# A change to a kernel

A Trainium2 kernel in raw Bass. Each change is traced through the code before it is run; then its result is given, and at the end why.

## The inputs

From the reference program:

~~~python
D_MODEL = 1024
BATCH = 1
SEQ = 256
DEPTH = 2
DEC_BATCH = 8
DEC_SEQ = 1
PAST_LEN = 2048
PAGE_SIZE = 128
N_EVEN = (DEPTH + 1) // 2
N_ODD = DEPTH // 2
MIX_A = D_MODEL // 2
MIX_B = D_MODEL - MIX_A
HG_HEAD_DIM = 128
HG_HEADS = MIX_A // HG_HEAD_DIM
GDN_HEAD_DIM = 128
GDN_HEADS = MIX_B // GDN_HEAD_DIM
GDN_CONV = 4
POOL_WINDOWS = (2, 4, 8, 16)
POOL_GROUPS = len(POOL_WINDOWS)
POOL_GROUP_DIM = D_MODEL // POOL_GROUPS
POOL_BUF = max(POOL_WINDOWS) - 1
D_FF = ((8 * D_MODEL // 3 + 127) // 128) * 128
IN_EVEN = 4 * MIX_A + 4 * MIX_B + 2 * GDN_HEADS
HG_CHUNK = 32
GDN_CHUNK = 64
EPS = 1e-6
kernel_name = 'hybrid_hgrn2_gdn_pool_decoder_step'
~~~

The reference program's inputs, by name, type and shape:

~~~text
x_prompt: float32 [1, 256, 1024]
x_sample: float32 [8, 1, 1024]
state_hgrn: float32 [1, 8, 4, 128, 128]
state_gdn: float32 [1, 8, 4, 128, 128]
state_gdn_conv: float32 [1, 8, 3, 1536]
state_pool: float32 [1, 8, 15, 1024]
hgrn_lb: float32 [1, 512]
w_in_even: float32 [1, 1024, 4104]
hgrn_norm_w: float32 [1, 128]
gdn_conv_w: float32 [1, 4, 1536]
gdn_a_log: float32 [1, 4]
gdn_dt_bias: float32 [1, 4]
gdn_norm_w: float32 [1, 128]
w_out_even: float32 [1, 1024, 1024]
pool_w_in: float32 [1, 1024, 1024]
pool_w_group: float32 [1, 4, 256, 256]
pool_scale: float32 [1, 1024]
norm_ffn1: float32 [2, 1024]
ffn1_w_gate: float32 [2, 1024, 2816]
ffn1_w_up: float32 [2, 1024, 2816]
ffn1_w_down: float32 [2, 2816, 1024]
norm_mix: float32 [2, 1024]
norm_ffn2: float32 [2, 1024]
ffn2_w_gate: float32 [2, 1024, 2816]
ffn2_w_up: float32 [2, 1024, 2816]
ffn2_w_down: float32 [2, 2816, 1024]
final_norm: float32 [1024]
~~~

## The kernel

This version passes the check below. Parts that the changes do not touch are left out, as marked.

~~~python
from contextlib import ExitStack
import numpy as np
import concourse.bass as bass
from concourse import mybir
F32 = mybir.dt.float32
F32R = mybir.dt.float32r
BF16 = mybir.dt.bfloat16
U16 = mybir.dt.uint16
ALU = mybir.AluOpType
ACT = mybir.ActivationFunctionType
P = 128
EPS = 1e-6
PROMPT, NSAMP = 256, 8
TOK = PROMPT + NSAMP
CH = PROMPT // P
D, DFF = 1024, 2816
KD, KF = D // P, DFF // P
BLK = 256
NB = DFF // BLK
HEADS, DH = 4, 128
# ... lines 21 to 24 left out
WINDOWS = (2, 4, 8, 16)
PBUF = max(WINDOWS) - 1
# ... lines 27 to 33 stand in the diff
GROUPS = (3, 2, 1, 0)
ORDER5 = (6, 7, 4, 5, 2, 3, 0, 1)
SUMB = (7, 5, 7, 7, 0, 2, 0)
POOLED = (5, 7, 8, 8, 7, 8, 6)
FFN_SLOTS = NB * 4 + KF
# ... lines 39 to 41 left out
S_PROJ = FFN_SLOTS
S_WOUT = S_PROJ + 32
# ... lines 44 to 47 left out
def build(nc, A, O_):
# ... lines 49 to 56 left out
    with ctx:
# ... lines 58 to 65 left out
        hn = sb("hn", [P, KD, TOK])
# ... lines 67 to 72 left out
        lvl = sb("lvl", [P, 2 * LEVELS + 1, P], BF16)
# ... lines 74 to 79 left out
        with ExitStack() as ffn_space:
            x_hi = sb("x_hi", [P, KD, TOK], F32R, ffn_space)
            x_lo = sb("x_lo", [P, KD, TOK], F32R, ffn_space)
            a_hi = sb("a_hi", [P, KF, TOK], F32R, ffn_space)
            a_lo = sb("a_lo", [P, KF, TOK], F32R, ffn_space)
            sg = sb("sg", [P, 2, TOK], on=ffn_space)
            pr = sb("pr", [P, 2, TOK], on=ffn_space)
        XH = sb("XH", [P, KD * TOK])
        XL = sb("XL", [P, KD * TOK])
        HS1, HS2, TOTS = XL[:, 0:512], XL[:, 512:1024], XL[:, 1024:2048]
        PT = sb("PT", [P, 32, TOK])
        C = sb("C", [P, CT, TOK])
        O = sb("O", [P, KD, TOK])
        DEC = sb("DEC", [P, 8, P])
        AT = sb("AT", [P, 8, P])
# ... lines 95 to 113 left out
        S1 = sb("S1", [P, 4, P])
        S2 = sb("S2", [P, 4, P])
# ... lines 116 to 121 stand in the diff
        SBUFS = sb("SBUFS", [P, 2, NSAMP, P])
        def SV(j):
            if j in (2, 3):
                return O[:, :, :].rearrange("p a t -> p (a t)")[:, (j - 2) * 1088:(j - 2) * 1088 + 1024]\
                    .rearrange("p (b n) -> p b n", n=P)
# ... lines 127 to 132 stand in the diff
        RN2 = sb("RN2", [P, TOK])
        KVH = sb("KVH", [P, 2, 32], F32R)
# ... lines 135 to 142 left out
        SMALL = sb("SMALL", [P, 384])
# ... lines 144 to 147 left out
        ps = ctx.enter_context(nc.psum_tensor("ps", [P, 8, 512], F32))
        psA = ps[:, 4:6, :].rearrange("p b (i n) -> p (b i) n", n=P)
        psC = ps[:, 0:2, :].rearrange("p b (i n) -> p (b i) n", n=P)
# ... lines 151 to 164 left out
        def st(name):
            if name not in stage_sem:
                stage_sem[name] = sem(name)
            return stage_sem[name]
# ... lines 169 to 173 left out
        rstd2 = rstd[:, :].unsqueeze(1).broadcast_to([P, 2, TOK])
        def group_w(half):
            return (DEC, AT)[half][:, :, :].rearrange("p a b -> p (a b)").rearrange("p (a n) -> p a n", n=256)
# ... lines 177 to 191 left out
        def half_cols(flat, l, side):
            return flat.rearrange("p (j two r) -> p j two r", two=2, r=1 << l)[:, :, side, :]
        def span(c):
            return slice(2 * P - 1, P - 1, -1) if c else slice(0, P)
        def tiles(a, l, side):
            return a.rearrange("p h (j two r) -> p h j two r", two=2, r=1 << l)[:, :, :, side, :]
        turned = [(slice(0, P), slice(0, P)), (slice(P, PROMPT), span(1)), (slice(PROMPT, TOK), slice(PROMPT, TOK))]
        def conv_acc(c):
            return (DEC, AT, VN)[c // 4][:, :, :].rearrange("p a b -> p (a b)")[:, c % 4 * PROMPT:(c % 4 + 1) * PROMPT]
# ... lines 201 to 209 left out
        def _(sp):
# ... lines 211 to 214 left out
            def cols(w, half, c0):
                return w[half * 512:(half + 1) * 512, :].rearrange("(k p) n -> p k n", p=P)[:, :, bass.ds(c0, BLK)]
# ... lines 217 to 241 left out
            for n, b in enumerate(PROJ):
                for half in range(2):
                    load4(S_PROJ + 2 * n + half, cols(w_in[0], half, b * BLK))
            for q, (n, half) in enumerate(WO):
                load4(S_WOUT + q, cols(w_out[0], half, n * BLK))
# ... lines 247 to 251 left out
            for half in range(2):
                cols_y = slice(half * 512, (half + 1) * 512)
                for c in range(CH):
                    sp.wait_ge(st(f"y_ok{c}"), half + 1)
                    sp.dma_start(y_prompt[0, c * P:(c + 1) * P, cols_y], PTf[:, c * D + half * 512:c * D + half * 512 + 512])\
# ... lines 257 to 261 left out
        def even_scalar(act, tick, link, norm, root):
            A = nc.scalar
            def slots(lo, hi):
                for q in range(lo, hi):
                    tick(S_PROJ + q)
            def tap0(c0):
                act.wait_ge(p_ready, c0 // 2 + 2 if c0 == 8 else (2 if c0 == 4 else 4))
                for c in range(c0, c0 + 4):
                    w = C_CONV + (CONV - 1) * CT + c
                    ins = A.activation(conv_acc(c), PT[:, 16 + c, 0:PROMPT], ACT.Identity, scale=par[:, w:w + 1])
# ... lines 272 to 276 left out
            A.copy(CB[:, :, :], ps[:, 6, 0:CT * 24].rearrange("p (c r) -> p c r", c=CT)).then_inc(st("conv_hist"), 1)
# ... lines 278 to 280 left out
            A.activation(GB[:, 6, :], GB[:, 7, :], ACT.Sigmoid).then_inc(st("gate_act"), 1)
# ... lines 282 to 291 left out
            for g in range(2):
                for c in range(CH):
# ... lines 294 to 304 stand in the diff
            act.wait_ge(st("cum_mm"), 2)
            A.activation(QE[:, :, :], psA[:, 4:8, :], ACT.Exp)
            A.activation(SMALL[:, 64:68], psA[:, 0:4, P - 1], ACT.Exp)
            A.activation(SMALL[:, 68:72], psA[:, 4:8, 0], ACT.Exp).then_inc(st("ebl"), 1)
            slots(16, 18)
            act.wait_ge(st("ncum"), 1)
            A.activation(SMALL[:, 48:56], SMALL[:, 40:48], ACT.Exp, scale=-1.0).then_inc(st("ebt"), 1)
# ... lines 312 to 314 left out
            A.activation(RN[:, :], ps[:, 7, 0:TOK], ACT.Sqrt, bias=eps[:, 0:1]).then_inc(st("norm_root"), 1)
# ... lines 316 to 319 left out
            A.activation(C[:, 8:12, PROMPT:TOK], C[:, 8:12, PROMPT:TOK], ACT.Silu).then_inc(st("conv_silu"), 1)
            def decay_state(j):
                act.wait_ge(st(f"samp_in{j if j < 6 else j - 6}"), 16 if j < 6 else 32)
                h = j % 4
                for b in range(NSAMP):
                    col = SMALL[:, 96 + 8 * h + b:97 + 8 * h + b] if j < 4 else GG[:, h, PROMPT + b:PROMPT + b + 1]
# ... lines 326 to 332 left out
            act.wait_ge(st("conv"), 2)
            act.wait_ge(st("crow_T"), 1)
# ... lines 335 to 341 stand in the diff
            slots(26, 27)
            act.wait_ge(st("tiles_T"), 1)
            A.copy(VT[:, :, :], psB).then_inc(st("tiles_copied"), 1)
            slots(27, 28)
            A.activation(qpv, qa[:, :, 0:PROMPT], ACT.Silu)
            A.activation(SMALL[:, 224:256].rearrange("p (h b) -> p h b", h=4), qa[:, :, PROMPT:TOK],
# ... lines 348 to 350 left out
            A.copy(READS, ps[:, 6, :]).then_inc(st("read_rows"), 1)
# ... lines 352 to 354 left out
            A.copy(HVT, psD).then_inc(st("tiles_copied"), 1)
            act.wait_ge(st("samp_vn"), 1)
            A.copy(KVH[:, 0, :].rearrange("p (h b) -> p h b", h=4), C[:, 4:8, PROMPT:TOK])
            A.copy(KVH[:, 1, :], WV[:, 0, :]).then_inc(st("kv_hi"), 1)
            slots(31, 32)
            gates = [lambda: A.activation(PT[:, 12:16, :], PT[:, 12:16, :], ACT.Sigmoid),
                     lambda: A.activation(PT[:, 28:32, :], PT[:, 28:32, :], ACT.Silu).then_inc(st("gates"), 1)]
            def read_rows(y):
                act.wait_ge(st("samp_read"), y + 2)
                A.copy(HREADS[y], ps[:, 7, 0:128]).then_inc(st("read_rows"), 1)
            for l in range(1, LEVELS):
# ... lines 366 to 368 left out
                A.copy(X, psX).then_inc(st("inv_xc"), 1)
                if l > 1:
                    act.wait_ge(st("inv_u"), l - 1)
                    for side, bank in ((0, psV), (1, psT)):
                        if l < LEVELS - 1:
                            ins = A.copy(tiles(UP, l, side), tiles(bank, l, side))
                        else:
                            ins = A.copy(U[:, 4 * side:4 * side + 4, :], bank)
# ... lines 377 to 380 left out
                if l == 1:
                    act.wait_ge(st("kv3"), 1)
                    A.copy(KVH[:, 0, :], SMALL[:, 192:224])
                    A.copy(KVH[:, 1, :].rearrange("p (h b) -> p h b", h=4), PT[:, 8:12, PROMPT:TOK])\
                        .then_inc(st("kv_hi"), 1)
                if l == LEVELS - 1:
# ... lines 387 to 397 left out
            A.copy(S1[:, :, :], psA[:, 0:4, :]).then_inc(st("s1"), 1)
            act.wait_ge(st("tiles_T"), 5)
            A.copy(HKT, psC).then_inc(st("tiles_copied"), 1)
            act.wait_ge(st("hs_mm"), 1)
            A.copy(HS1, ps[:, 2, :]).then_inc(st("hs1"), 1)
# ... lines 403 to 405 left out
            A.activation(hn[:, 0:4, 0:PROMPT], psC.rearrange("p (h c) t -> p h (c t)", h=4), ACT.Square)
            act.wait_ge(st("so"), 2)
            A.activation(hn[:, 0:4, PROMPT:TOK], O[:, 0:4, PROMPT:TOK], ACT.Square).then_inc(st("norm_sq"), 1)
            act.wait_ge(st("norm_ss"), 2)
            act.wait_ge(st("qk_n"), 2)
            A.activation(RN[:, 0:HALF], ps[:, 2, 0:HALF], ACT.Sqrt, bias=eps[:, 0:1], scale=1.0 / DH).then_inc(st("norm_root"), 1)
            samples_stored(act, (4, 5))
            def round_o(tiles):
                for k in tiles:
                    act.wait_ge(st("o_norm"), k + 1)
                    A.copy(x_hi[:, k, :], O[:, k, :]).then_inc(st("o_hi"), 1)
# ... lines 417 to 420 left out
            A.activation(hn[:, 4:8, PROMPT:TOK], O[:, 4:8, PROMPT:TOK], ACT.Square).then_inc(st("norm_sq"), 1)
            round_o(range(2, 4))
            act.wait_ge(st("norm_ss"), 3)
            A.activation(RN2[:, 0:HALF], ps[:, 6, 0:HALF], ACT.Sqrt, bias=eps[:, 0:1], scale=1.0 / DH).then_inc(st("norm_root"), 1)
# ... lines 425 to 439 left out
        def _(act):
            chain = [0]
            def link(ins):
                chain[0] += 1
                ins.then_inc(act_chain, 1)
                act.wait_ge(act_chain, chain[0])
            def tick(s, i=None):
                w = s + LEAD
                if w >= TOTAL:
                    return
                if w >= SPL:
                    act.wait_ge(used, v(w - SPL + 1, i, 8))
                act.wait_ge(raw_in[w % RAW], v(16 * (w // RAW + 1), i, 16 * 8 // RAW))
                nc.scalar.copy(w_hi[:, w % SPL, :], raw[:, w % RAW, :]).then_inc(hi_done, 1)
            def square(n, z, d):
                act.wait_ge(x_done, 8 * n + z + 1)
                nc.scalar.activation(hn[:, d, :], x[:, d, :], ACT.Square).then_inc(sq_done, 1)
# ... lines 457 to 475 left out
            def ffn(n):
# ... lines 477 to 482 left out
                def round_a(b, i=None):
                    act.wait_ge(prod_done, v(b + 1, i, 2))
                    f = 2 * (b - b0) if i is None else i * 4 + 2 * (b - b0)
                    nc.scalar.copy(a_hi[:, bass.ds(f, 2), :], pr[:, :, :]).then_inc(ahi_done, 1)
                def blk(b, i=None):
# ... lines 488 to 497 left out
                    if (n, b) == (3, b0):
                        act.wait_ge(st("prow_T"), 1)
                        nc.scalar.copy(PROW, ps[:, 3, 0:256]).then_inc(st("prow"), 1)
# ... lines 501 to 521 left out
            for z in range(1, KD, 2):
                act.wait_ge(x_T, z + 1)
                nc.scalar.copy(x[:, z, :], ps[:, z, 0:TOK]).then_inc(st("x_odd"), 1)
            act.wait_ge(st("par_T"), 1)
            nc.scalar.copy(par[:, 0:C_CONV], ps[:, 0, TOK:TOK + C_CONV]).then_inc(st("par_ok"), 1)
# ... lines 527 to 544 left out
            nc.scalar.copy(par[:, C_CONV:NPAR], ps[:, 4, C_CONV:NPAR]).then_inc(st("par_ok"), 1)
# ... lines 546 to 558 left out
            for half in range(2):
                nc.scalar.activation(PTf[:, half * 512:(half + 1) * 512], ps[:, 2 + half, :], ACT.Identity,
# ... lines 561 to 565 left out
        def even_vector(dve, tick, link, residual, weighted, root_inverse):
            V = nc.vector
            left = [0]
            def evacuate(n):
                while left[0] <= n:
                    evac(left[0])
                    left[0] += 1
            def slots(lo, hi):
                for q in range(lo, hi):
                    if q > 5:
                        evacuate(q // 2 - 1)
                    tick(S_PROJ + q)
            def tap(c0, j):
                back = CONV - 1 - j
                for c in range(c0, c0 + 4):
                    w = C_CONV + j * CT + c
                    acc = conv_acc(c)[:, back:PROMPT]
                    ins = V.scalar_tensor_tensor(acc, PT[:, 16 + c, 0:PROMPT - back], par[:, w:w + 1], acc, ALU.mult,
                                                 ALU.add)
                return ins
            def evac(n):
                dve.wait_ge(used, S_PROJ + 2 * n + 2)
# ... lines 588 to 592 left out
            evacuate(0)
            dve.wait_ge(st("ab_in"), 48)
            V.tensor_tensor(WAB[:, :, 0:8], WAB[:, :, 0:8], par[:, 8:16].unsqueeze(2).broadcast_to([P, KD, 8]), ALU.mult)\
                .then_inc(st("wab"), 1)
            slots(2, 4)
            evacuate(1)
# ... lines 599 to 615 left out
            evacuate(3)
            dve.wait_ge(st("gate_act"), 2)
            link(V.tensor_tensor(GB[:, 2, :], GB[:, 2, :], GB[:, 4, :], ALU.add))
            V.tensor_scalar(GB[:, 5, :], GB[:, 2, :], ab8[:, 2:3], -1.0, ALU.mult, ALU.mult).then_inc(st("gate_rows"), 1)
            slots(8, 9)
# ... lines 621 to 626 stand in the diff
            slots(11, 13)
            dve.wait_ge(st("conv_hist"), 1)
            dve.wait_ge(p_ready, 6)
            def wall(j):
                return par[:, C_CONV + j * CT:C_CONV + (j + 1) * CT].unsqueeze(2).broadcast_to([P, CT, NSAMP])
            cs = C[:, :, PROMPT:TOK]
            hist = CB[:, :, :].rearrange("p c (b r) -> p c b r", r=CONV - 1)
            tmp = SMALL[:, 256:256 + CT * NSAMP].rearrange("p (c b) -> p c b", c=CT)
            link(V.tensor_tensor(cs, PT[:, 16:28, PROMPT:TOK], wall(CONV - 1), ALU.mult))
# ... lines 636 to 644 left out
            for y in range(2):
                ins = V.tensor_tensor(SMALL[0:8, 256 + 32 * y:288 + 32 * y].rearrange("p (h b) -> p h b", h=4),
                                      GB[:, 5 + y, PROMPT:TOK].unsqueeze(1).broadcast_to([8, 4, NSAMP]),
                                      ident[0:8, 4 * y:4 * y + 4].unsqueeze(2).broadcast_to([8, 4, NSAMP]), ALU.mult)
            ins.then_inc(st("gate_rows"), 1)
            slots(13, 14)
            evacuate(6)
# ... lines 652 to 657 left out
            evacuate(7)
            link(tap(8, 1))
            tap(8, 0).then_inc(st("conv"), 1)
            dve.wait_ge(st("gb_tok"), 1)
            tokv = SMALL[:, 0:32].rearrange("p (c y j) -> p c y j", c=2, y=2)
            beta = SMALL[:, 56:64]
            V.tensor_copy(beta.rearrange("p (c h) -> p c h", c=2), tokv[:, :, 1, 4:8])
            link(V.tensor_scalar(SMALL[:, 72:80].rearrange("p (c h) -> p c h", c=2), tokv[:, :, 1, 4:8], -1.0,
                                 None, ALU.mult))
            dve.wait_ge(st("cum_mm"), 1)
            V.tensor_scalar(SMALL[:, 40:48], ps[:, 6, 32:40], -1.0, None, ALU.mult).then_inc(st("ncum"), 1)
# ... lines 669 to 671 left out
            for i in range(8):
                ins = V.tensor_scalar(DEC[:, i, :], psA[:, i, :], SMALL[:, 40 + i:41 + i], 0.0, ALU.add, ALU.min)
# ... lines 674 to 676 left out
            link(V.reciprocal(RN[:, :], RN[:, :]))
            V.tensor_scalar(RN[:, :], RN[:, :], qscale[:, 0:1], None, ALU.mult).then_inc(st("norm_r"), 1)
# ... lines 679 to 685 left out
            V.tensor_copy(SMALL[:, 80:84], DEC[:, 0:4, P - 1])
            link(V.tensor_copy(SMALL[:, 84:88], DEC[:, 4:8, 0]))
            def by_chunk(a):
                return a[:, :, :].rearrange("p (c h) n -> p c h n", c=CH)
            def masks(a):
                return a[:, :, :].unsqueeze(2).broadcast_to([P, CH, 4, P])
# ... lines 692 to 697 left out
            for i in range(8):
                ins = V.scalar_tensor_tensor(AT[:, i, :], psA[:, i, :], SMALL[:, 72 + i:73 + i], AT[:, i, :],
# ... lines 700 to 709 left out
            smp = slice(PROMPT, TOK)
# ... lines 711 to 715 left out
            for bh in range(2):
                for y in range(2):
                    ins = V.tensor_copy(QK4[:, :, bh, :, 2 * bh + y],
                                        C[:, 4 * y:4 * y + 4, PROMPT + 4 * bh:PROMPT + 4 * bh + 4])
# ... lines 720 to 722 left out
            rdq = SMALL[:, 352:384]
            def hbb(ap):
                return ap.rearrange("p h (bh bl) -> p h bh bl", bh=2)
            def kv_parts(y, keys, values):
# ... lines 727 to 731 left out
                V.tensor_copy(k3[:, 0:2, :], hi[:, 0, :].unsqueeze(1).broadcast_to([P, 2, 32]))
                V.tensor_copy(v3[:, 0:3:2, :], hi[:, 1, :].unsqueeze(1).broadcast_to([P, 2, 32]))
                V.tensor_tensor(hb(k3[:, 2, :]), keys, hb(hi[:, 0, :]), ALU.subtract)
                V.tensor_tensor(hb(v3[:, 1, :]), values, hb(hi[:, 1, :]), ALU.subtract).then_inc(st("kv3"), 1)
            def kv_rows(y):
# ... lines 737 to 739 left out
                V.tensor_tensor(KM[:, :, :], ps[0:96, 7, 256:384].unsqueeze(1).broadcast_to([96, HEADS, P]),
                                headm[:, :].unsqueeze(2).broadcast_to([96, HEADS, P]), ALU.mult)
                V.tensor_tensor(VM[:, :, :], ps[0:96, 7, 384:512].unsqueeze(1).broadcast_to([96, NSAMP, P]),
                                diagm[:, :].unsqueeze(2).broadcast_to([96, NSAMP, P]), ALU.mult)\
                    .then_inc(st("kv_rows"), 1)
            idb = ident[:, :].unsqueeze(1).broadcast_to([P, 8, P])
            def mask(m, n=4):
                return lvl[:, m, :].bitcast(U16).unsqueeze(1).broadcast_to([P, n, P])
            def halves(m, l, side, n=4):
                return half_cols(lvl[:, m, :].bitcast(U16), l, side).unsqueeze(1).broadcast_to([P, n, P >> (l + 1), 1 << l])
# ... lines 750 to 752 left out
            def merge(a, l, bank):
                c0, c1 = parts_of(bank, l)
                V.copy_predicated(tiles(a[:, 4:8, :], l, 0), halves(LEVELS + l, l, 0), c0)
                return V.copy_predicated(tiles(a[:, 0:4, :], l, 1), halves(l, l, 1), c1)
            def merge_att(l):
                return V.copy_predicated(tiles(ATT, l, 1),
                                         halves(l, l, 1, 8),
                                         tiles(psC, l, 1))
# ... lines 761 to 766 left out
            for side, m in ((0, LEVELS), (1, 0)):
# ... lines 768 to 771 left out
            V.copy_predicated(T[:, 4:8, :], mask(LEVELS), psX)
            V.copy_predicated(T[:, 0:4, :], mask(0), psX).then_inc(st("inv_tc"), 1)
            slots(29, 30)
# ... lines 775 to 780 stand in the diff
            for z in range(2):
                for bh in range(2):
                    ins = V.tensor_copy(HQ4[:, :, z, bh, :, 2 * z + bh], hq[:, :, z, bh, :])
            ins.then_inc(st("qk4"), 1)
            rdh = SMALL[:, 256:288].rearrange("p (y z bh bl) -> p y z bh bl", y=2, z=2, bh=2)
            def read_columns(y):
                dve.wait_ge(st("read_T"), y + 2)
# ... lines 788 to 794 stand in the diff
            link(V.tensor_tensor(hbb(hb(tmp2)), hbb(C[:, 8:12, smp]), rd[:, :, :, :, 1], ALU.subtract))
# ... lines 796 to 824 stand in the diff
                dve.wait_ge(st("samp_outer"), j + 1)
                V.tensor_tensor(SV(j), SV(j), psD, ALU.add).then_inc(st("samp_new"), 1)
            kv_rows(0)
            for r in range(LEVELS + 1):
                if 1 <= r < LEVELS:
                    dve.wait_ge(st("inv_t"), r)
                if 1 <= r < LEVELS - 1:
                    merge(T, r, psT).then_inc(st("inv_tc"), 1)
                elif r == LEVELS - 1:
                    dve.wait_ge(st("inv"), r)
                    V.copy_predicated(tiles(U[:, 4:8, :], r, 1), halves(r, r, 1), tiles(psT, r, 1))
                    V.copy_predicated(tiles(U[:, 0:4, :], r, 0), halves(LEVELS + r, r, 0), tiles(psT, r, 0))\
                        .then_inc(st("inv"), 1)
                if r == LEVELS:
                    dve.wait_ge(st("tiles_T"), 4)
                    read_columns(1)
                    V.tensor_tensor(KT[:, :, :], psA, SMALL[:, 80:88].unsqueeze(2).broadcast_to([P, 8, P]), ALU.mult)\
                        .then_inc(st("kt"), 1)
                    dve.wait_ge(st("vn_mm"), 1)
                    V.tensor_tensor(VN[:, 0:4, :], psB[:, 0:4, :], beta[:, 0:4].unsqueeze(2).broadcast_to([P, 4, P]),
                                    ALU.mult).then_inc(st("vn"), 1)
                dve.wait_ge(st("hg_att"), r + 1)
# ... lines 847 to 867 stand in the diff
            dve.wait_ge(st("samp_kq_mm"), 2)
            dve.wait_ge(st("qk4"), 4)
            V.tensor_tensor(WV[:, 2, :], ps[:, 7, 128:160], vn, ALU.mult)
# ... lines 871 to 877 stand in the diff
            link(V.tensor_tensor(VN[:, 4:8, :], psA[:, 4:8, :],
                                 SMALL[:, 52:56].unsqueeze(2).broadcast_to([P, 4, P]), ALU.mult))
            V.tensor_tensor(VT[:, 4:8, :], VT[:, 4:8, :], VN[:, 4:8, :], ALU.subtract).then_inc(st("rhs1"), 1)
# ... lines 881 to 887 stand in the diff
            V.tensor_tensor(VN[:, 4:8, :], psB[:, 0:4, :], beta[:, 4:8].unsqueeze(2).broadcast_to([P, 4, P]), ALU.mult)\
                .then_inc(st("vn"), 1)
            dve.wait_ge(st("hs_mm"), 2)
            V.tensor_tensor(HS2, HS2, ps[:, 3, :], ALU.add).then_inc(st("hs2"), 1)
            dve.wait_ge(st("gates"), 2)
            dve.wait_ge(st("norm_sq"), 2)
            V.tensor_tensor(O[:, 0:4, 0:PROMPT], psC.rearrange("p (h c) t -> p h (c t)", h=4),
                            PT[:, 12:16, 0:PROMPT], ALU.mult)
            V.tensor_tensor(O[:, 0:4, smp], O[:, 0:4, smp], PT[:, 12:16, smp], ALU.mult).then_inc(st("o_gated"), 1)
            def factors(y):
                f = (RN, RN2)[y][:, 0:HALF]
                dve.wait_ge(st("norm_root"), y + 2)
                V.reciprocal(f, f).then_inc(st("norm_r"), 1)
            def scaled(k):
                dve.wait_ge(st("norm_bc"), k // 4 + 3)
                dve.wait_ge(st("o_gated"), k // 4 + 1)
# ... lines 904 to 908 left out
            factors(0)
# ... lines 910 to 920 left out
            factors(1)
# ... lines 922 to 925 left out
            V.tensor_tensor(O[:, 4:8, smp], O[:, 4:8, smp], PT[:, 28:32, smp], ALU.mult).then_inc(st("o_gated"), 1)
# ... lines 927 to 946 left out
        def odd_vector(dve, tick, link, residual, root_inverse):
# ... lines 948 to 958 left out
            V.tensor_tensor(SMALL[:, 64:128].rearrange("p (g n) -> p g n", g=4), ps[:, 1, 0:64].rearrange("p (g n) -> p g n", g=4),
                            cnt[:, :, 15:16].broadcast_to([P, 4, 16]), ALU.mult).then_inc(st("hist_sums"), 1)
            end = PAD + PROMPT
# ... lines 962 to 995 left out
            def link(ins):
                chain[0] += 1
                ins.then_inc(dve_chain, 1)
                dve.wait_ge(dve_chain, chain[0])
            def tick(s, i=None):
                w = s + LEAD
                if w >= TOTAL:
                    return
                dve.wait_ge(hi_done, v(w + 1, i, 8))
                nc.vector.tensor_tensor(w_lo[:, w % SPL, :], raw[:, w % RAW, :],
                                        w_hi[:, w % SPL, :].bitcast(F32), ALU.subtract).then_inc(lo_done, 1)
# ... lines 1007 to 1144 left out
        def even_tensor(pe, mm, three, blk_slot, first_slots, xw_slot):
# ... lines 1146 to 1149 left out
            def slots(lo, hi):
                for q in range(lo, hi):
                    n = q // 2
                    if n >= 2 and q % 2 == 0:
                        pe.wait_ge(p_ready, n - 1)
                    blk_slot(S_PROJ + q, q % 2, 2 * ((n + 1) % 2))
# ... lines 1156 to 1183 left out
            ins.then_inc(st("tok_T"), 1)
            pe.wait_ge(st("gate_rows"), 3)
            mm(ps[:, 7, 0:64], ones[0:8, :], SMALL[0:8, 256:320], start=True, stop=True).then_inc(st("gb_rows_mm"), 1)
            slots(16, 17)
            pe.wait_ge(st("gb_tok"), 1)
# ... lines 1189 to 1277 left out
            for r in range(LEVELS + 1):
                inverse = 1 <= r < LEVELS
# ... lines 1280 to 1284 left out
                if 2 <= r < LEVELS:
# ... lines 1286 to 1289 left out
                if r == LEVELS:
                    pe.wait_ge(st("inv"), LEVELS)
# ... lines 1292 to 1297 left out
                    ins.then_inc(st("vn_mm"), 1)
                if r == 0:
# ... lines 1300 to 1310 stand in the diff
                    pe.wait_ge(st("inv_xc"), r)
                    pe.wait_ge(st("inv"), r)
                    for h in range(4):
                        if r < LEVELS - 1:
# ... lines 1315 to 1342 left out
            pe.wait_ge(st("kt"), 1)
            pe.wait_ge(st("vn"), 1)
# ... lines 1345 to 1351 stand in the diff
            ins.then_inc(st("tiles_T"), 1)
            pe.wait_ge(st("s1"), 1)
# ... lines 1354 to 1363 left out
            pe.wait_ge(st("rhs1"), 1)
            for h in range(4):
# ... lines 1366 to 1374 stand in the diff
            def mean_squares(y, bank):
                pe.wait_ge(st("norm_sq"), y + 2)
                for i in range(2):
                    for h in range(4):
                        ins = mm(ps[32 * h:32 * h + 32, bank, 0:HALF], part_sel[:, 16 - 16 * i:48 - 16 * i],
                                 hn[:, 4 * y + h, i * HALF:(i + 1) * HALF], start=i == 0, stop=i == 1)
                ins.then_inc(st("norm_ss"), 1)
            def factors(y, f):
                pe.wait_ge(st("norm_r"), y + 2)
                for h in range(4):
                    rows = slice(32 * h, 32 * h + 32)
                    for i in range(2):
                        row = 32 * h + 16 * i
                        ins = mm(ps[:, 4 * y + h, i * HALF:(i + 1) * HALF], ident[rows, row:row + 1].broadcast_to([32, P]),
                                 f[rows, 0:HALF], start=True, stop=True)
                ins.then_inc(st("norm_bc"), 1)
# ... lines 1391 to 1394 left out
            for h in range(4):
                if h == 1:
                    mean_squares(0, 2)
# ... lines 1398 to 1410 stand in the diff
                if q == 0:
                    pe.wait_ge(st("o_norm"), 2)
                for k4 in range(4):
                    k = 4 * half + k4
                    if (q, k4) == (0, 1):
                        mean_squares(1, 6)
                    if (q, k4) == (1, 2):
                        pe.wait_ge(st("s2"), 1)
                        pe.wait_ge(st("o_gated"), 2)
                        factors(1, RN2[:, :])
                    pe.wait_ge(st("o_lo"), k + 1)
                    for j in range(2):
                        ins = three(ps[:, 2 * n + j, 0:TOK], s, k4 * BLK + j * P, x_hi[:, k, :], x_lo[:, k, :],
                                    k == 0, k == KD - 1)
                ins.then_inc(used, 1)
        def odd_tensor(pe, mm, three, first_slots, xw_slot):
# ... lines 1427 to 1445 left out
            for m, g in enumerate(GROUPS):
                pe.wait_ge(st("pool_d"), m + 1)
                for j in range(2):
                    for kk in range(2):
                        w = group_w(g // 2)[:, 2 * (g % 2) + kk, j * P:(j + 1) * P]
                        ins = mm(ps[:, (2 * m + 2) % 8 + j, 0:TOK], w, hn[:, 2 * g + kk, :], start=kk == 0, stop=kk == 1)
                ins.then_inc(st("group_done"), 1)
            pe.wait_ge(x_done, 8 * 5 + 2)
            for y in range(2):
                for j in range(4):
                    ins = mm(ps[32 * j:32 * j + 23, 3, y * P:(y + 1) * P], up[:, 2 * j + y, PAD + PROMPT - PBUF:PAD + TOK],
# ... lines 1457 to 1459 left out
        def _(pe):
# ... lines 1461 to 1467 left out
            def blk_slot(s, half, banks, i=None, k_wait=None, hi=x_hi, lo=x_lo, order=range(KD)):
                pe.wait_ge(lo_done, v(s + 1, i, 8))
                for k in order[4 * half:4 * half + 4]:
# ... lines 1471 to 1477 left out
            def xw_slot(s, half, banks, n=None, i=None):
                order = ORDER5 if n == 5 else range(KD)
                blk_slot(s, half, banks, i, n is not None and (lambda k: (xwlo_done, 8 * n + order.index(k) + 1)),
                         *parts(n), order)
            def norm(n):
                alone = range(POOLED[n], KD)
                for z in alone:
                    pe.wait_ge(sq_done, 8 * n + z + 1)
                    mm(ps[:, sum_bank(n), 0:TOK], mean_w[:, :], hn[:, tile_of(n, z), :], start=z == alone[0], stop=False)
# ... lines 1487 to 1620 left out
        def _(pool):
            G = nc.gpsimd
            n_chain = [0]
            def link(ins):
                n_chain[0] += 1
                ins.then_inc(pool_chain, 1)
                pool.wait_ge(pool_chain, n_chain[0])
# ... lines 1628 to 1634 left out
            link(G.memset(ab8[:, :], 0.0))
            pool.dma_start(ab8[0:4, 0:1], dt_bias.rearrange("a h -> h a")).then_inc(st("ab_in"), 16)
            pool.dma_start(ab8[0:4, 1:2], a_log.rearrange("a h -> h a")).then_inc(st("ab_in"), 16)
            link(G.memset(WAB[:, :, :], 0.0))
            pool.dma_start(WAB[:, :, 0:8], w_in[0, :, 4096:4104].rearrange("(k p) n -> p k n", p=P))\
                .then_inc(st("ab_in"), 16)
            def sum_squares(n):
                acc = hn[:, tile_of(n, 0), :]
                pool.wait_ge(sq_done, 8 * n + 1)
                for z in range(1, POOLED[n]):
                    pool.wait_ge(sq_done, 8 * n + z + 1)
                    ins = G.tensor_tensor(acc, acc, hn[:, tile_of(n, z), :], ALU.add)
# ... lines 1647 to 1650 left out
            G.memset(causal[:, :, :], 1.0)
            link(G.memset(strict[:, :, :], 1.0))
            for c, d in ((0, 1), (1, -1)):
                G.affine_select(out=causal[:, c, :], in_=causal[:, c, :], compare_op=ALU.is_ge, fill=0.0, base=0,
                                pattern=[[d, P]], channel_multiplier=-d)
                G.affine_select(out=strict[:, c, :], in_=strict[:, c, :], compare_op=ALU.is_gt, fill=0.0, base=0,
                                pattern=[[d, P]], channel_multiplier=-d)
            G.memset(lvl[:, 0:2 * LEVELS, :], 0.0)
            link(G.tensor_copy(lvl[:, 2 * LEVELS, :], ident[:, :]))
            for l in range(LEVELS):
# ... lines 1661 to 1663 left out
                for m, side, lo, hi in ((l, 1, 0, h - 1), (LEVELS + l, 0, h, 2 * h - 1)):
                    part = lvl[:, m, :].rearrange("p (j two r) -> p j two r", two=2, r=h)[:, :, side, :]
                    link(G.memset(part, 1.0))
                    link(G.affine_select(out=part, in_=part, compare_op=ALU.is_ge, fill=0.0, base=-lo,
                                         pattern=pat, channel_multiplier=1))
                    link(G.affine_select(out=part, in_=part, compare_op=ALU.is_ge, fill=0.0, base=hi,
                                         pattern=neg, channel_multiplier=-1))
            link(G.memset(qscale[:, :], 1.0))
            for h in range(4):
                ins = G.memset(qscale[32 * h:32 * h + 16, :], DH ** -0.5)
# ... lines 1674 to 1677 left out
            link(G.memset(SEL[:, :, :], 1.0))
            for gi, w in enumerate(WINDOWS):
                link(G.affine_select(out=SEL[:, gi, :], in_=SEL[:, gi, :], compare_op=ALU.is_ge, fill=0.0,
                                     base=-(PBUF - (w - 1)), pattern=[[-PBUF, NSAMP]], channel_multiplier=1))
                ins = G.affine_select(out=SEL[:, gi, :], in_=SEL[:, gi, :], compare_op=ALU.is_ge, fill=0.0,
# ... lines 1683 to 1703 left out
            link(G.memset(part_sel[:, :], 0.0))
            G.memset(part_sel[:, 16:32], 1.0).then_inc(st("consts"), 1)
            pool.wait_ge(st("consts"), 4)
            pool.wait_ge(x_done, 8 * 2)
            pool.wait_ge(used, S_PROJ + 3)
            load_state(2)
            G.memset(KTf[:, 128:256], 0.0).then_inc(st("qk_zero"), 1)
            G.memset(KTf[:, 768:896], 0.0).then_inc(st("qk_zero"), 1)
# ... lines 1712 to 1717 stand in the diff
            for j in range(8):
                pool.wait_ge(st("samp_new"), j + 1)
# ... lines 1720 to 1724 left out
            pool.wait_ge(st("hs2"), 1)
            pool.dma_start(hg_p[0, 0].rearrange("h k v -> k h v"), HS2.rearrange("p (h n) -> p h n", h=4))\
# ... lines 1727 to 1731 left out
            for half in range(2):
                pool.wait_ge(used, S_FFN[2] + 10 + 12 * half)
                pool.dma_start(group_w(half), pool_grp[0, 2 * half:2 * half + 2]
# ... lines 1735 to 1751 left out
_OUTS = [(1, PROMPT, D), (NSAMP, 1, D), (1, 1, HEADS, DH, DH), (1, 1, HEADS, DH, DH), (1, 1, CONV - 1, 3 * MIX),
         (1, 1, PBUF, D), (1, NSAMP, HEADS, DH, DH), (1, NSAMP, HEADS, DH, DH), (1, NSAMP, CONV - 1, 3 * MIX),
         (1, NSAMP, PBUF, D)]
def kernel(**inputs):
# ... lines 1756 to 1758 left out
    arrays, ins, outs = {}, [], []
    for name in _INS:
        a = np.ascontiguousarray(inputs[name])
        arrays[f"in_{name}"] = a
        ins.append(nc.dram_tensor(f"in_{name}", a.shape, mybir.dt.from_np(a.dtype), kind="ExternalInput").ap())
    for i, shape in enumerate(_OUTS):
        outs.append(nc.dram_tensor(f"out_{i}", shape, F32, kind="ExternalOutput").ap())
# ... lines 1766 to 1768 left out
~~~

## The check

Each version is built for the chip and then run in the instruction-level simulator with its race detector on. The run must end, and the outputs must be finite and agree with the reference within bounds. A version can fail by a data race, a semaphore race, a deadlock, NaN or inf, wrong values, a read of memory that it has not written, or a refusal by the build. The simulator fills memory that was never written with NaN and refuses most reads of bytes that still belong to an earlier tile.

## Change 1, to the kernel above

~~~diff
--- before.py
+++ after.py
@@ -27,7 +27,7 @@
 PAD = PBUF + 1
 LEVELS = 7
 SLOT = 1024
-WARM, HOLD = 13, 8
+WARM, HOLD = 9, 8
 RAW, SPL = 4, 4
 LEAD = SPL - 1
 READ = {1: 4, 2: 5, 4: 6, 5: 7}
@@ -116,6 +116,7 @@
         PTf = PT[:, :, :].rearrange("p a b -> p (a b)")
         QP, KS = PTf[:, 16 * TOK:16 * TOK + 1024], PTf[:, 16 * TOK + 1024:16 * TOK + 2048]
         ATT = PTf[:, 16 * TOK + 2048:16 * TOK + 3072].rearrange("p (i n) -> p i n", n=P)
+        QG = hn[:, :, :].rearrange("p a b -> p (a b)")[:, 0:1024]
         HVT = PTf[:, 0:1024].rearrange("p (i n) -> p i n", n=P)
         HKT = PTf[:, 1024:2048].rearrange("p (i n) -> p i n", n=P)
         GG = sb("GG", [P, 4, TOK])
@@ -127,6 +128,9 @@
             if j in (4, 5):
                 return XH[:, (j - 4) * 1024:(j - 3) * 1024].rearrange("p (b n) -> p b n", n=P)
             return SBUFS[:, j % 2]
+        def total(l):
+            off = sum(1024 >> (m + 1) for m in range(l))
+            return TOTS[:, off:off + (512 >> l)]
         RN = sb("RN", [P, TOK])
         part_sel = sb("part_sel", [P, 48])
         qscale = sb("qscale", [P, 1])
@@ -294,11 +298,11 @@
                     A.activation(C[:, 4 * g:4 * g + 4, c * P:(c + 1) * P], conv_sums(g, c), ACT.Silu)
             A.activation(C[:, 0:8, PROMPT:TOK], C[:, 0:8, PROMPT:TOK], ACT.Silu).then_inc(st("conv_silu"), 1)
             slots(14, 15)
+            act.wait_ge(st("tok_T"), 1)
+            A.copy(SMALL[:, 0:32], ps[:, 6, 0:32]).then_inc(st("gb_tok"), 1)
             act.wait_ge(st("conv_silu"), 1)
             A.activation(hn[:, :, :], C[:, 0:8, :], ACT.Square).then_inc(st("norm_sq"), 1)
             slots(15, 16)
-            act.wait_ge(st("tok_T"), 1)
-            A.copy(SMALL[:, 0:32], ps[:, 6, 0:32]).then_inc(st("gb_tok"), 1)
             act.wait_ge(st("gb_rows_mm"), 1)
             A.activation(SMALL[:, 96:128], ps[:, 7, 0:32], ACT.Exp)
             A.copy(SMALL[:, 128:160], ps[:, 7, 32:64]).then_inc(st("bs"), 1)
@@ -335,7 +339,7 @@
             qa, fa = PT[:, 0:4, :], PT[:, 4:8, :]
             qpv = QP.rearrange("p (h t) -> p h t", h=4)
             ksv = KS.rearrange("p (h t) -> p h t", h=4)
-            A.activation(GG[:, :, :], fa, ACT.Sigmoid)
+            A.activation(GG[:, :, :], fa, ACT.Sigmoid).then_inc(st("hg_g"), 1)
             A.activation(ksv, fa[:, :, 0:PROMPT], ACT.Sigmoid, scale=-1.0)
             A.activation(SMALL[:, 192:224].rearrange("p (h b) -> p h b", h=4), fa[:, :, PROMPT:TOK],
                          ACT.Sigmoid, scale=-1.0)
@@ -621,6 +625,7 @@
             dve.wait_ge(st("tap0"), 2)
             link(tap(0, 2))
             slots(9, 10)
+            evacuate(4)
             link(tap(0, 1))
             slots(10, 11)
             link(tap(0, 0))
@@ -775,6 +780,8 @@
             dve.wait_ge(st("hg_in"), 1)
             link(V.tensor_scalar(SMALL[:, 224:256], SMALL[:, 224:256], DH ** -0.5, None, ALU.mult))
             V.tensor_tensor(WV[:, 3, :], SMALL[:, 192:224], SMALL[:, 224:256], ALU.mult).then_inc(st("samp_kq"), 1)
+            link(V.scalar_tensor_tensor(QG.rearrange("p (h t) -> p h t", h=4), QP.rearrange("p (h t) -> p h t", h=4),
+                                        DH ** -0.5, GG[:, :, 0:PROMPT], ALU.mult, ALU.mult))
             V.tensor_scalar(QP, QP, DH ** -0.5, None, ALU.mult).then_inc(st("hg_q"), 1)
             dve.wait_ge(st("qk_zero"), 2)
             hq = SMALL[:, 224:256].rearrange("p (y z bh bl) -> p y z bh bl", y=2, z=2, bh=2)
@@ -788,7 +795,7 @@
                 V.tensor_copy(rdh[:, y].rearrange("p z bh bl -> p (z bh) bl"),
                               ps[:, 7, 256 + 128 * y:384 + 128 * y].rearrange("p (bl m) -> p m bl", bl=4)[:, 0:4, :])\
                     .then_inc(st("qk4"), 1)
-            slots(30, 31)
+            evacuate(14)
             V.memset(ATT[:, :, :], 0.0).then_inc(st("hg_merge"), 1)
             dve.wait_ge(st("read_T"), 1)
             V.tensor_copy(hbb(hb(rdq)), rd[:, :, :, :, 0])
@@ -796,29 +803,22 @@
             V.tensor_tensor(vn, tmp2, SMALL[:, 128:160], ALU.mult).then_inc(st("samp_vn"), 1)
             kv_parts(0, C[:, 4:8, smp], hb(vn))
             g = GG[:, :, 0:PROMPT]
-            tots = []
             def level_update(l):
                 half = 1 << l
                 n = 1024 // (2 * half)
-                off = sum(1024 >> (m + 1) for m in range(l))
                 if l == 0:
                     gv = g.rearrange("p h (j two) -> p h j two", two=2)
-                    left, right = gv[:, :, :, 0], gv[:, :, :, 1]
-                    nxt = TOTS[:, 0:n].rearrange("p (h j) -> p h j", h=4)
-                    q4 = QP.rearrange("p (h j two) -> p h j two", h=4, two=2)[:, :, :, 1]
+                    lb, rb = gv[:, :, :, 0], gv[:, :, :, 1]
+                    q4 = QG.rearrange("p (h j two) -> p h j two", h=4, two=2)[:, :, :, 1]
                     k4 = KS.rearrange("p (h j two) -> p h j two", h=4, two=2)[:, :, :, 0]
-                    lb, rb = left, right
                 else:
-                    tv = tots[-1].rearrange("p (j two) -> p j two", two=2)
-                    left, right, nxt = tv[:, :, 0], tv[:, :, 1], TOTS[:, off:off + n]
-                    q4 = QP.rearrange("p (j two r) -> p j two r", two=2, r=half)[:, :, 1, :]
+                    tv = total(l - 1).rearrange("p (j two) -> p j two", two=2)
+                    q4 = QG.rearrange("p (j two r) -> p j two r", two=2, r=half)[:, :, 1, :]
                     k4 = KS.rearrange("p (j two r) -> p j two r", two=2, r=half)[:, :, 0, :]
-                    lb = left.unsqueeze(2).broadcast_to([P, n, half])
-                    rb = right.unsqueeze(2).broadcast_to([P, n, half])
-                V.tensor_tensor(q4, q4, lb, ALU.mult)
-                V.tensor_tensor(k4, k4, rb, ALU.mult)
-                V.tensor_tensor(nxt, left, right, ALU.mult).then_inc(st("hg_lvl"), 1)
-                tots.append(TOTS[:, off:off + n])
+                    lb = tv[:, :, 0].unsqueeze(2).broadcast_to([P, n, half])
+                    rb = tv[:, :, 1].unsqueeze(2).broadcast_to([P, n, half])
+                V.tensor_tensor(k4, k4, rb, ALU.mult).then_inc(st("hg_k"), 1)
+                V.tensor_tensor(q4, q4, lb, ALU.mult).then_inc(st("hg_lvl"), 1)
             evacuate(15)
             def new_state(j):
                 dve.wait_ge(st("samp_dec"), j + 1)
@@ -847,21 +847,20 @@
                 if r == 0:
                     dve.wait_ge(st("hg_merge"), 1)
                     V.copy_predicated(ATT[:, :, :], mask(2 * LEVELS, 8), psC).then_inc(st("hg_merge"), 1)
-                    V.tensor_tensor(QP.rearrange("p (h t) -> p h t", h=4), QP.rearrange("p (h t) -> p h t", h=4), g,
-                                    ALU.mult).then_inc(st("hg_lvl"), 1)
                 else:
-                    dve.wait_ge(st("hg_lvl"), r)
+                    dve.wait_ge(st("hg_lvl"), r - 1)
                     dve.wait_ge(st("hg_merge"), r + 1)
                     merge_att(r - 1).then_inc(st("hg_merge"), 1)
-                if r:
+                    if r == 2:
+                        dve.wait_ge(st("hg_tot"), 1)
                     level_update(r - 1)
                 new_state(r)
                 if r == 1:
                     kv_parts(1, hb(SMALL[:, 192:224]), PT[:, 8:12, smp])
                 if r == 3:
                     kv_rows(1)
-                if r == 4:
-                    tick(S_PROJ + 31)
+                if r in (4, 5):
+                    tick(S_PROJ + 26 + r)
                 if r == 5:
                     read_columns(0)
             samples_stored(dve, (2, 3))
@@ -871,7 +870,7 @@
             link(V.tensor_tensor(hb(WV[:, 4, :]), hb(ps[:, 7, 160:192]), PT[:, 8:12, smp], ALU.mult))
             V.tensor_tensor(O[:, 4:8, smp], hb(rdq), hb(WV[:, 2, :]), ALU.add).then_inc(st("so"), 1)
             V.tensor_tensor(O[:, 0:4, smp], hb(SMALL[:, 256:288]), hb(WV[:, 4, :]), ALU.add).then_inc(st("so"), 1)
-            totc = tots[-1].rearrange("p (h c) -> p h c", h=4)[:, :, 1:2].broadcast_to([P, 4, P])
+            totc = total(LEVELS - 1).rearrange("p (h c) -> p h c", h=4)[:, :, 1:2].broadcast_to([P, 4, P])
             hs1v, hs2v = [a.rearrange("p (h n) -> p h n", h=4) for a in (HS1, HS2)]
             dve.wait_ge(st("s1_mm"), 2)
             dve.wait_ge(st("ebt"), 1)
@@ -881,7 +880,7 @@
             dve.wait_ge(st("s1"), 1)
             V.tensor_tensor(S2[:, :, :], S1[:, :, :], SMALL[:, 68:72].unsqueeze(2).broadcast_to([P, 4, P]), ALU.mult)
             dve.wait_ge(st("hs1"), 1)
-            dve.wait_ge(st("hg_lvl"), LEVELS + 1)
+            dve.wait_ge(st("hg_tot"), 1)
             link(V.tensor_tensor(hs2v, hs1v, totc, ALU.mult))
             dve.wait_ge(st("vn_mm"), 2)
             dve.wait_ge(st("rhs1"), 1)
@@ -1300,11 +1299,13 @@
                     pe.wait_ge(st("hg_q"), 1)
                     pe.wait_ge(st("tiles_copied"), 2)
                 else:
-                    pe.wait_ge(st("hg_lvl"), r)
                     pe.wait_ge(st("hg_merge"), r + 1)
+                    if r > 1:
+                        pe.wait_ge(st("hg_lvl"), r - 1)
                 def attention(lo, hi):
                     for i in range(lo, hi):
-                        ins = mm(psC[:, i, :], KS[:, i * P:(i + 1) * P], QP[:, i * P:(i + 1) * P], start=True, stop=True)
+                        ins = mm(psC[:, i, :], KS[:, i * P:(i + 1) * P], (QG if r else QP)[:, i * P:(i + 1) * P], start=True,
+                                 stop=True)
                     return ins
                 attention(0, 4)
                 if inverse:
@@ -1345,7 +1346,7 @@
             for h in range(4):
                 ins = mm(psA[:, h, :], KT[:, h, :], VN[:, h, :], start=True, stop=True)
             ins.then_inc(st("s1_mm"), 1)
-            pe.wait_ge(st("hg_lvl"), LEVELS + 1)
+            pe.wait_ge(st("hg_k"), LEVELS)
             pe.wait_ge(st("hg_merge"), LEVELS + 2)
             for i in range(8):
                 ins = tr(psC[:, i, :], KS[:, i * P:(i + 1) * P], ident[:, :])
@@ -1366,9 +1367,10 @@
                 ins = mm(psB[:, h, :], U[:, h, :], VT[:, 4 + h, :], start=True, stop=True)
             ins.then_inc(st("vn_mm"), 1)
             pe.wait_ge(st("hs1"), 1)
+            pe.wait_ge(st("hg_lvl"), LEVELS)
             for h in range(4):
                 mm(psC[:, 2 * h, :], HVT[:, 2 * h, :], ATT[:, 2 * h, :], start=True, stop=True)
-                q1 = QP[:, (2 * h + 1) * P:(2 * h + 2) * P]
+                q1 = QG[:, (2 * h + 1) * P:(2 * h + 2) * P]
                 mm(psC[:, 2 * h + 1, :], HS1[:, h * P:(h + 1) * P], q1, start=True, stop=False)
                 ins = mm(psC[:, 2 * h + 1, :], HVT[:, 2 * h + 1, :], ATT[:, 2 * h + 1, :], start=False, stop=True)
             ins.then_inc(st("ho_mm"), 1)
@@ -1398,13 +1400,13 @@
                 mm(psA[:, 4 + h, :], S1[:, h, :], QE[:, h, ::-1], start=True, stop=False)
                 ins = mm(psA[:, 4 + h, :], VN[:, 4 + h, :], DEC[:, 4 + h, ::-1], start=False, stop=True)
             ins.then_inc(st("o_mm"), 1)
+            pe.wait_ge(st("hs2"), 1)
+            pe.wait_ge(st("o_gated"), 1)
+            factors(0, RN[:, :])
             pe.wait_ge(st("so"), 2)
             for h in range(4):
                 ins = mm(psB[:, 4 + h, :], KT[:, 4 + h, :], VN[:, 4 + h, :], start=True, stop=True)
             ins.then_inc(st("s2_mm"), 1)
-            pe.wait_ge(st("hs2"), 1)
-            pe.wait_ge(st("o_gated"), 1)
-            factors(0, RN[:, :])
             for q, (n, half) in enumerate(WO):
                 s = S_WOUT + q
                 pe.wait_ge(lo_done, s + 1)
@@ -1712,6 +1714,19 @@
             pool.wait_ge(st("crow"), 1)
             pool.dma_start(conv_p[0, 0], CROW[0:3, :]).then_inc(st("conv_rows_out"), 16)
             pool.dma_start(conv_s[0, :, CONV - 2, :], CROW[3:11, :]).then_inc(st("conv_rows_out"), 16)
+            pool.wait_ge(st("hg_g"), 1)
+            for l in range(LEVELS):
+                out = total(l)
+                if l == 0:
+                    gv = GG[:, :, 0:PROMPT].rearrange("p h (j two) -> p h j two", two=2)
+                    out, sides = out.rearrange("p (h j) -> p h j", h=4), (gv[:, :, :, 0], gv[:, :, :, 1])
+                else:
+                    tv = total(l - 1).rearrange("p (j two) -> p j two", two=2)
+                    sides = (tv[:, :, 0], tv[:, :, 1])
+                ins = G.tensor_tensor(out, *sides, ALU.mult)
+                if l < LEVELS - 1:
+                    link(ins)
+            ins.then_inc(st("hg_tot"), 1)
             pool.wait_ge(used, S_PROJ + 32)
             load_state(4)
             load_state(5)
~~~

### Trace

1. Hunks in order:
- `WARM` goes 13 to 9; its use is not printed.
- `QG` is added: a view of `hn`, elements 0:1024.
- `total(l)` is added: a view of `TOTS`.
- `gb_tok` copy (bank 6 to SMALL 0:32) moves ahead of the Square.
- `hg_g` increment is added on the GG sigmoid.
- `evacuate(4)` is added before `tap(0, 1)`.
- QG is written before `hg_q`.
- `slots(30, 31)` becomes `evacuate(14)`.
- `level_update` works on KS and QG, gains `hg_k`, and drops the totals.
- The r loop drops the g multiply, shifts the `hg_lvl` counts and ticks at r 4 and 5.
- `totc` uses `total(6)`; HS2 waits on `hg_tot`.
- PE attention uses QG for r > 0, with shifted waits; KS transposes wait on `hg_k` 7; `ho_mm` waits on `hg_lvl` 7.
- `factors(0)` moves before `s2_mm`.
- GpSimd computes all seven totals after `hg_g`.

2. `gb_tok`: `tok_T` is a PE signal and the copy reads bank 6 after it. PE waits for `gb_tok` after its slot 16, and the copy now comes sooner. SMALL 0:32 is not touched by the Square. Nothing printed turns this into a wait that cannot be met.

3. `evacuate(4)` waits for `used` S_PROJ+10, i.e. slots 0..9 done. Vector ticks through q=9 have supplied low parts up to slot 12 (LEAD is 3). ScalarE supplies high parts independently. PE needs `p_ready` n-1 = 3 for n=4, which `evacuate(2)` gives. No cycle.

4. Tick count: slots through 29 are ticked earlier, then q=30 at r=4 and q=31 at r=5, since 26+4=30 and 26+5=31. They prepare S_PROJ+33 and +34, the second and third output weights. Slot 31 of the projection was prepared by tick 28, so `evacuate(14)` and `evacuate(15)` still terminate.

5. QG bytes: 1024 floats of `hn` cover tiles 0..3 (4*264 = 1056). The writer is one Vector instruction whose `link` waits for completion, before the in-place QP scaling. The qk squares in `hn` have been consumed by the norm matmuls, whose root ScalarE already took, with Vector after it. Later, ScalarE's Square into `hn[:, 0:4, 0:PROMPT]` comes with its read of psC, the output of the `ho_mm` group that read QG; its preceding waits are left out. The Vector product itself reads psC, and the same group supplies both.

6. Level recurrence. At r=0 PE reads KS and QP. At r=1 it needs q times g, which QG already holds, so only `hg_merge` 2 is needed. At r=2 it waits for `hg_lvl` 1, meaning level 0 applied; at r=7 for 6. Vector at r=1 waits for `hg_att` 2 before level 0 changes KS and QG, at r=2 for `hg_lvl` 1. At r=7 level 6 raises both counters to 7. `hg_k` 7 and `hg_lvl` 7 are reachable. At r=2 `total(0)` is first read by Vector, behind `hg_tot`; level 0 at r=1 reads GG only.

7. Totals arithmetic: offsets are 0, 512, 768, 896, 960, 992, 1008 with lengths 512, 256, 128, 64, 32, 16, 8, ending at 1016 of 1024. Inside `TOTS`. The six `link` calls order GpSimd read-after-write between Q7 steps. The operands are all SBUF, legal for GpSimd, and `tensor_tensor` mult is an ordinary op there.

8. Who else owns the bytes of `TOTS`? `TOTS = XL[:, 1024:2048]`. `x_hi`, `x_lo`, `a_hi`, `a_lo` live in `with ExitStack() as ffn_space:`, which closes before `XH` and `XL` are allocated. `x_hi` and `XH` are both 8*264 = 2112 words, likewise `x_lo` and `XL`. The reused space therefore puts XL on `x_lo`. This agrees with `load_state(4)`, whose slot is in XH, being held behind `pool.wait_ge(used, S_PROJ + 32)`.

9. Who reads `x_lo` then? `blk_slot(S_PROJ + q, q % 2, ...)` passes no `hi`/`lo`, so the defaults `x_hi`, `x_lo` apply. Odd q handles k = 4..7, i.e. words 1056..2111, which overlaps `TOTS` 1024..2047. Slot 31 is the last such reader, and slots 27 and 29 read the same words. Even slots read k = 3, words 792..1055, which meets the first 32 words of `TOTS`.

10. Before the change the first writer of `TOTS` was Vector's `level_update(0)`, after `evacuate(15)`, which waits for `used` S_PROJ+32. Every projection had finished reading. The new writer is GpSimd, and its nearest wait is `pool.wait_ge(st("hg_g"), 1)`; the `used` S_PROJ+32 wait comes after the loop.

11. Does `hg_g` imply those projections? ScalarE issues the sigmoid with `hg_g` and only later runs `slots(26, 27)`. That tick makes the high part of slot 29; slots 30 and 31 need ticks 27 and 28. PE waits for `lo_done` s+1, which depends on `hi_done`. So slots 29 and 31 cannot even start until ScalarE has passed the sigmoid. `hg_g` can fire before they read `x_lo`.

12. Could an earlier GpSimd wait cover it? The printed ones ahead are `used` S_PROJ+3, `crow`, and the constants. ScalarE waits for `crow_T` just before the sigmoid; the copy giving `crow` is left out, but the printed chain carries no `used` S_PROJ+32. Nor does PE wait on any GpSimd signal that follows the totals before slots 29 and 31. Neither direction is ordered.

13. Effect: GpSimd writes 512 words of level 0 while PE is still to read low halves at k=4..7 in slots 29 and 31. If the writes land first, sigmoid values near 0..1 replace tiny rounding remainders and V or gate projections go wrong too. The overlap of addresses with no ordering semaphore is reached before any output comparison.

14. Remaining: `factors(0)` fills banks 0..3. `hs2` and `o_gated` free banks 3 and 0..1, `norm_r` frees 2. In the former order `s2_mm` was followed directly by `factors(0)` without a wait for its reader; psB's definition is left out, so this swap shows no conflict in printed lines.

15. Weighing: counters close and QG is ordered as far as printed. The GpSimd totals write into `x_lo`'s bytes while late projection slots are still to read them, with no wait between. The detector should report a race; wrong values would be only the follow-on.

Verdict before the run: it fails with a data race (chance of passing: 6 in 100).

### Result

The version failed with a data race.

~~~text
RaceCondition: Single-core race (core 0)
WRITE(XL) without proper synchronization with prior op READ(x_lo) which is PE instruction #2365, but this WRITE is only synchronized with PE instructions through #2313.
Prior Instruction I-5412 :  PE Matmult out=[dt.float32@ps_set:[[4096, 128], [1, 264]]] in=[dt.float32r@x_lo_set+792:[[2112, 128], [1, 264]], dt.float32r@w_hi_set+768:[[4096, 128], [1, 128]]] start_tensor_calc=False stop_tensor_calc=False tile_size=(128, 128) tile_position=(0, 0) 
Current Instruction I-9126 :  PL TensorTensor wait:S[hg_g]>=1 out=[dt.float32@XL_set+1024:[[2112, 128], [1, 512]]] in=[dt.float32@GG_set:[[1056, 128], [264, 4], [2, 128]], dt.float32@GG_set+1:[[1056, 128], [264, 4], [2, 128]]] op=AluOpType.mult  update:S[pool_chain]++1
~~~

## Trying a fix

Steps 8 to 12 found it. The write `XL_set+1024`, 512 words, is `total(0)`; PE #2365 reads `x_lo_set+792`, 264 words, tile k = 3, sharing 1024:1056. The `used` count of `S_PROJ + 32` must precede the loop, as Vector's `evacuate(15)` formerly ensured.

~~~diff
--- before.py
+++ after.py
@@ -1716,4 +1716,5 @@
             pool.dma_start(conv_s[0, :, CONV - 2, :], CROW[3:11, :]).then_inc(st("conv_rows_out"), 16)
             pool.wait_ge(st("hg_g"), 1)
+            pool.wait_ge(used, S_PROJ + 32)
             for l in range(LEVELS):
                 out = total(l)
@@ -1728,5 +1729,4 @@
                     link(ins)
             ins.then_inc(st("hg_tot"), 1)
-            pool.wait_ge(used, S_PROJ + 32)
             load_state(4)
             load_state(5)
~~~

All projection reads of `x_lo` then precede the first total, and `load_state(4)` keeps its guard. No cycle appears: Vector passes `evacuate(15)` before it waits for `hg_tot` at r = 2, and PE needs no total to finish its projections. The remaining risk is a second fault hidden by the first, most likely around `QG` in `hn` or the moved `factors(0)`, whose neighbouring lines are partly left out. The printed waits around both look sufficient. Chance of passing: 88 in 100.

The patched version passed the check.

The pass confirms that the reported order was the fault and that no race, deadlock or wrong value remained in the simulator. It settles nothing about the chip. The patch cures the fault: the totals stay on GpSimd but can no longer start at `hg_g` alone. "must precede the loop" is too strong, since other bytes for `TOTS` would also remove the overlap. The message bears the cause out without a left-out line, but the try's "PE needs no total to finish its projections" rests on PE lines that are partly left out; the pass shows only that no deadlock occurred.

## Why change 1 failed

The deciding rule is in the Trainium skill, "Trainium Architecture — The Big Picture": engines run in parallel and meet only through semaphores, so unordered access to shared memory is a hazard. Before the change, Vector wrote the totals behind `evacuate(15)`, which waits for `used` at `S_PROJ + 32`. A chip could be harmed too: PE could read totals as low parts of the activations. This was not run on one.

The trace in hindsight. The forecast was right. Steps 8 to 11 decided it, and step 9 even gave the reported 32 words. The patched version bears them out.

Step 13 is loose in "512 words of level 0 while PE is still to read low halves at k=4..7": those reads are still to come, but level 0 ends at word 1535, so it meets the tail of k = 3, then k = 4 and 5; later totals reach 6 and 7. It also names only slots 29 and 31, while the reported read of k = 3 belongs to an even slot. Its "sigmoid values" are products of two sigmoids, and its "V or gate projections" rests on the left-out `PROJ`.

Step 14 is loose in "followed directly by `factors(0)`": waits on `hs2` and `o_gated` stood between. Step 12 omits `x_done`, 8 * 2, and its "Nor does PE wait on any GpSimd signal" rests on left-out PE lines. Step 8's placement was inferred from equal sizes, and the message settles it. The claims on `psB` in step 14 and on the Square's waits in step 5 rest on left-out lines.

To carry over. When a computation moves to another engine, list the waits that stood before its first write on the old engine, here `evacuate(15)`. Then check that the new engine's wait still covers every reader of the aliased bytes.
